# A change to a kernel

A Trainium2 kernel in raw Bass. Each change is traced through the code before it is run; then its result is given, and at the end why.

## The inputs

From the reference program:

~~~python
D_MODEL = 1024
BATCH = 1
SEQ = 512
DEPTH = 2
GRID_W = 64
CTX_LEN = 256
N_MIXERS = 2
GLA_HEADS = 4
GLA_DK = D_MODEL // 2
GLA_DV = D_MODEL
GLA_DK_HEAD = GLA_DK // GLA_HEADS
GLA_DV_HEAD = GLA_DV // GLA_HEADS
GLA_LOW_RANK = 16
GLA_GATE_NORM = 16.0
GLA_CHUNK = 64
ROPE_BASE = 10000.0
NA_HEADS = 16
NA_HEAD_DIM = D_MODEL // NA_HEADS
NA_KH = 8
NA_KW = 16
D_FF = 2816
CONV_W = 3
EPS = 1e-6
MLA_HEADS = 8
QK_NOPE_DIM = 64
QK_ROPE_DIM = 32
QK_HEAD_DIM = QK_NOPE_DIM + QK_ROPE_DIM
V_HEAD_DIM = 64
Q_LORA_RANK = 384
KV_LORA_RANK = 256
ROPE_THETA = 10000.0
Q_BLOCK = 128
RWKV_HEAD_DIM = 64
RWKV_HEADS = 4
RWKV_WIDTH = RWKV_HEADS * RWKV_HEAD_DIM
DECAY_LORA = 64
AAA_LORA = 64
GATE_LORA = 128
MV_LORA = 32
GN_EPS = 64e-5
CONV_WIDTH = 256
CONV_K = 3
D_FF_2 = 4 * D_MODEL
N_BRANCH = 3
NORM_EPS = 1e-6
GATE_COLS = N_BRANCH * D_MODEL
MLA_COLS = Q_LORA_RANK + KV_LORA_RANK + QK_ROPE_DIM
RWKV_COLS = 3 * RWKV_WIDTH + DECAY_LORA + AAA_LORA + GATE_LORA
def setup_inputs(seed=0):
    out = dict(first_inputs(seed))
    for name, value in second_inputs(seed + 1).items():
        if name != "x":
            out[name + "_2"] = value
    return out
def setup_inputs(seed=0):
    import zlib
    import numpy as np
    out = dict(_drawn_inputs(seed))
    spreads = {}
    factors = {'norm1_g': 4.235,
     'norm2_g': 4.04,
     'ffn_conv_b': 6.329,
     'gla_a_b': 3.822,
     'gla_norm_g': 7.955,
     'na_rpb': 8.0,
     'mla_q_a_norm_2': 8.0,
     'mla_kv_a_norm_2': 6.423,
     'mla_q_norm_2': 8.0,
     'mla_k_norm_2': 8.0,
     'rwkv_w2_2': 5.763,
     'rwkv_a0_2': 4.202,
     'rwkv_k_k_2': 2.858,
     'rwkv_k_a_2': 2.706,
     'rwkv_ln_w_2': 3.156,
     'rwkv_ln_b_2': 8.0,
     'rwkv_v_mu_2': 3.514,
     'rwkv_v0_2': 7.405}
    for name, (base, spread) in spreads.items():
        noise = np.random.default_rng([zlib.crc32(name.encode()), seed]).standard_normal(out[name].shape)
        drawn = base * np.exp(spread * noise) if base else spread * noise
        out[name] = __import__('jax').numpy.asarray(drawn.astype(out[name].dtype))
    for name, factor in factors.items():
        out[name] = (out[name] * factor).astype(out[name].dtype)
    return out
~~~

## The kernel

This version passes the check below. Parts that the changes do not touch are left out, as marked.

~~~python
import numpy as np
import concourse.bass as bass
import concourse.mybir as mybir
F32 = mybir.dt.float32
I32 = mybir.dt.int32
FR = mybir.dt.float32r
ALU = mybir.AluOpType
ACT = mybir.ActivationFunctionType
AX = mybir.AxisListType
D = 1024
TL, TC = 512, 256
TA = TL + TC
# ... lines 13 to 27 left out
    at, out = 0, {}
# ... lines 29 to 36 left out
    at, out = 0, {}
# ... lines 38 to 51 left out
    def at(self, *key):
        if not key or key[0] is None:
            return None, 0
        if not self.sem:
            return None, 0
        return self.sem[key[0]], self.count[key]
# ... lines 58 to 63 left out
    def then_inc(self, sem, by):
        return self
class Port:
# ... lines 67 to 69 left out
    def up(self, name, *key):
        by = 16 if self.name == "sp" else 1
        assert self.ev.maker.setdefault(name, self.name) == self.name, name
        n = self.n[name] = self.n.get(name, 0) + by
        if key or name not in self.ev.count:
            if self.ev.sem:
                assert n <= self.ev.count[(name,) + key], (name, key)
            else:
                self.ev.count[(name,) + key] = n
        if self.name != "sp":
            self.own = (name, n)
        return self.ev.sem.get(name), by
    def wait_ge(self, sem, n):
        if sem is None or n <= self.seen.get(sem.name, 0):
            return
        self.seen[sem.name] = n
        if self.eng is not None:
            self.eng.wait_ge(sem, n)
# ... lines 88 to 102 left out
    def f(self, o, i, func, bias=0.0, scale=1.0, total=None):
        self.behind()
        return self.eng.activation(o, i, func, bias=bias, scale=scale, accum_out=total) if self.eng else Nothing()
# ... lines 106 to 119 left out
    def cp(self, o, i):
        self.behind()
        return self.eng.tensor_copy(o, i) if self.eng else Nothing()
# ... lines 123 to 145 left out
    for _ in gen:
# ... lines 147 to 150 left out
    def take(self, *key):
        b = self.ids[self.i % len(self.ids)]
        self.i += 1
        self.ev.bank[key] = (b, self.size)
        before = []
        for j in range(b, b + self.size):
            if self.freed.get(j) not in before:
                before.append(self.freed.get(j))
            self.freed[j] = key
        return self.PS[:, 512 * b:512 * (b + self.size)], [x for x in before if x]
def program(nc, T, out, ctx):
    ev = Events()
    at = ev.at
# ... lines 164 to 206 left out
    LAT, CTX, LOW = (TC, TL), (0, TC), (0, TL)
# ... lines 208 to 210 left out
        o, _ = VS[name]
# ... lines 212 to 221 left out
    def banks(ids, size=1):
        return Banks(ev, PS, ids, size, turn["freed"])
    def psum(*key):
        b, size = ev.bank.get(key, (0, 1))
        return PS[:, 512 * b:512 * (b + size)]
# ... lines 227 to 229 left out
        before = turn["used"].get(i)
# ... lines 231 to 255 left out
    class Split:
# ... lines 257 to 267 left out
        def act(self, act, upto):
            for j in range(self.made["act"], min(upto, len(self.specs))):
# ... lines 270 to 273 left out
                act.f(self.view(j, 0), raw((self.name, j), nk * cw), ACT.Copy).then_inc(*act.up("w_hi", self.name, j))
# ... lines 275 to 303 left out
    def emptied(pe, before):
        for x in before:
            pe.wait_ge(*at(*x))
    def square_act(act, st, n, s, seg, z):
        t0, tn = seg
        if n == 0:
            act.f(acc[:, t0:t0 + tn], X[:, n, t0:t0 + tn], ACT.Square, scale=1 / 32).then_inc(*act.up("sq", st, n, s))
        else:
            act.f(sqt[z][:, 0:tn], X[:, n, t0:t0 + tn], ACT.Square, scale=1 / 32).then_inc(*act.up("sq", st, n, s))
    def square_add(e, name, st, n, s, seg, z):
        t0, tn = seg
# ... lines 315 to 327 left out
        for s, (t0, tn) in enumerate(segs):
# ... lines 329 to 334 left out
        for s, (t0, tn) in enumerate(segs):
# ... lines 336 to 355 left out
    def norm_dve(dve, st, segs, gain, shift, lo):
        late, z = [], 0
        def low():
# ... lines 359 to 363 left out
            if shift is not None:
                dve.stt(lo_, y, shift(k, s), hi_.bitcast(F32), ALU.add, ALU.subtract).then_inc(*dve.up("nl", st, k, s))
            else:
                dve.tt(lo_, y, hi_.bitcast(F32), ALU.subtract).then_inc(*dve.up("nl", st, k, s))
# ... lines 368 to 379 left out
    def norm_act(act, st, segs, shift, hi):
        z = 0
        for k in range(8):
            for s, (t0, tn) in enumerate(segs):
# ... lines 384 to 389 left out
                else:
                    act.f(o, y, ACT.Copy).then_inc(*act.up("nh", st, k, s))
# ... lines 392 to 423 left out
    def ada_act(act, i, g0, g1):
        for g in range(g0, g1):
# ... lines 426 to 431 left out
            act.f(arow_[:, :], psum("ada_row", i, g), ACT.Copy).then_inc(*act.up("ada_row", i, g))
# ... lines 433 to 458 left out
    QK = [ga(2 * TA).rearrange("p (w t) -> p w t", w=2) for _ in range(2)]
# ... lines 460 to 471 left out
    S = [[ga(256), ga(256)], [ga(256), ga(256)]]
# ... lines 473 to 505 left out
        for _ in levels(0):
# ... lines 507 to 551 left out
    def gla_sp(sp):
# ... lines 553 to 558 left out
        def project(h):
            stream(sp, ("g_qk", h), ("gla_in_full", "g_full", h, 1, 1), [(W, 0, 8, h * 128, 128), (W, 0, 8, 512 + h * 128, 128)])
            stream(sp, ("g_v", h), ("gla_in_full", "gv_full", h, 5), [(W, 0, 8, 1024 + h * 256, 256)])
# ... lines 562 to 571 left out
    def gla_pe(pe):
        rg = banks(range(8))
# ... lines 574 to 578 left out
        for s, (t0, tn) in enumerate(LC):
# ... lines 580 to 585 left out
        cur = {"rg": rg}
        def project(h):
            wq, wk = slot(("g_qk", h), (8, 128), (8, 128))
            pe.wait_ge(*loaded("g_qk", h))
            for q, wt in enumerate((wq, wk)):
                for s, (t0, tn) in enumerate((CTX, LAT)):
                    o, before = cur["rg"].take("gla_made", "g_in", h, q, s)
                    emptied(pe, before)
                    for k in range(8):
                        t = pe.mm(o[:, 0:tn], wt[:, k, :], H[:, k, t0:t0 + tn], k == 0, k == 7)
                        if k == 7:
                            t.then_inc(*pe.up("gla_in_full", "g_full", h, q, s))
                        if k % 4 == 3:
                            yield
                    yield
                o, before = cur["rg"].take("roped", "rope_u", h, q)
                emptied(pe, before)
                pe.wait_ge(*at("gla_made", "g_in", h, q, 1))
                pe.wait_ge(*at("ld_perm_g"))
                pe.mm(o, permg, QK[h % 2][:, q, TC:TA], True, True).then_inc(*pe.up("gla_in_full", "rope_full", h, q))
                yield
                yield
                yield
            wv, = slot(("g_v", h), (8, 256))
            pe.wait_ge(*loaded("g_v", h))
            for c in range(6):
                o, before = cur["rg"].take("gla_made", "g_v", h, c)
                emptied(pe, before)
                for k in range(8):
                    t = pe.mm(o[:, 0:256], H[:, k, c * 128:c * 128 + 128], wv[:, k, :], k == 0, k == 7)
                t.then_inc(*pe.up("gla_in_full", "gv_full", h, c))
                yield
                yield
# ... lines 619 to 772 left out
        for part, _ in enumerate(gla_run(levels, chunks, inputs, project, gates, ready, back, finish, lambda i, a, b: ada_pe(pe, cur["rg"], i, a, b))):
            cur["rg"] = (banks([6, 7]), banks(range(8)))[part]
        pe.end("gla")
    def gla_act(act):
# ... lines 777 to 790 left out
        def project(h):
            z = h % 2
            for q, scl in enumerate((128 ** -0.5, 1.0)):
                for s, (t0, tn) in enumerate((CTX, LAT)):
                    yield
                    yield
                    act.wait_ge(*at("gla_in_full", "g_full", h, q, s))
                    if h >= 2:
                        act.wait_ge(*at("o_full", h - 2, 0, 5))
                    act.f(QK[z][:, q, t0:t0 + tn], psum("gla_made", "g_in", h, q, s)[:, 0:tn], ACT.Copy,
                          scale=scl).then_inc(*act.up("gla_made", "g_in", h, q, s))
                    yield
                yield
                yield
                yield
            for c in range(6):
                yield
                act.wait_ge(*at("gla_in_full", "gv_full", h, c))
                act.f(VB[z][:, c, :], psum("gla_made", "g_v", h, c)[:, 0:256], ACT.Copy).then_inc(*act.up("gla_made", "g_v", h, c))
                yield
# ... lines 811 to 818 left out
        def gates(h):
# ... lines 820 to 823 left out
            act.f(z2, z2, ACT.Exp, scale=-1.0).then_inc(*act.up("decay_exp", "l0"))
            act.f(z2, z2, ACT.Ln, bias=1.0).then_inc(*act.up("decay_exp", "l0", h))
            z = h % 2
            for d in (1, 0):
# ... lines 828 to 835 left out
                act.f(qe(h, d), B2[z][:, d, :], ACT.Exp, scale=sgn).then_inc(*act.up("decay_exp", "qe", h, d))
                act.f(EL[z][:, d, :], B2[z][:, d, :].rearrange("p (c s) -> p c s", s=CH)[:, :, lst], ACT.Exp,
                      scale=sgn).then_inc(*act.up("decay_exp", "el", h, d))
                act.f(kd(h, d), kd(h, d), ACT.Exp, scale=-sgn).then_inc(*act.up("decay_exp", "kde", h, d))
# ... lines 840 to 844 left out
        def back(h):
            for n, c in enumerate(back_order):
                yield
                if n < 5:
# ... lines 849 to 851 left out
                    act.f(KT[1][n % 2], psum("kt", h, 1, n)[:, 0:128], ACT.Copy).then_inc(*act.up("kt", h, 1, n))
                yield
                if n:
                    cs = slice(c * CH, c * CH + CH)
                    act.wait_ge(*at("o_full", h, 1, n))
                    act.f(O[:, 2 * h:2 * h + 2, cs], psum("o_b", h, n)[:, 0:256].rearrange("p (e t) -> p e t", e=2),
                          ACT.Copy).then_inc(*act.up("o_b", h, n))
                yield
        def levels(k):
            for l in range(LEV + 2):
                if l < LEV:
# ... lines 863 to 865 left out
                    act.f(D_[:, :, 0:hs], D_[:, :, 0:hs], ACT.Exp, scale=-1 / 16).then_inc(*act.up("ex"))
                    act.f(D_[:, :, hs:], D_[:, :, hs:], ACT.Exp, scale=1 / 16).then_inc(*act.up("ex", k, l))
                yield
        def chunks(k):
            h, seg = g_items[k]
            def key(x):
                c = 2 * seg + x
                if c < 5:
# ... lines 874 to 877 left out
                    act.f(KT[0][i % 2], psum("kt", h, 0, c)[:, 0:128], ACT.Copy).then_inc(*act.up("kt", h, 0, c))
# ... lines 879 to 886 left out
        def finish(h):
            for e_ in range(2):
# ... lines 889 to 892 left out
                act.f(hq[e_], O[:, 2 * h + e_, :], ACT.Square, scale=1 / 16).then_inc(*act.up("gla_gated", "fn_sq", h, e_))
            for n, (j, s) in enumerate(f_parts):
# ... lines 895 to 902 left out
                act.f(rtmp[:, 0:tn], psum("gla_normed", "gu", h, j, s)[:, 0:tn], ACT.Tanh, scale=0.5).then_inc(
# ... lines 904 to 913 left out
    def gla_dve(dve):
# ... lines 915 to 925 left out
        for s, (t0, tn) in enumerate(LC):
            dve.wait_ge(*at("decay_full", "t1_full", s))
            dve.cp(T1[0:32, t0:t0 + tn], psum("t1", s)[0:32, 0:tn]).then_inc(*dve.up("t1", s))
        def project(h):
            for q in range(2):
                x = QK[h % 2][:, q, TC:TA]
                for _ in range(6):
                    yield
                yield
                dve.wait_ge(*at("gla_in_full", "rope_full", h, q))
                dve.wait_ge(*at("ld_sin_g"))
                dve.tt(rtmp, psum("roped", "rope_u", h, q), sing, ALU.mult).then_inc(*dve.up("roped", "rope_u", h, q))
                yield
                dve.wait_ge(*at("rope_c", h, q))
                dve.tt(x, x, rtmp, ALU.add).then_inc(*dve.up("roped", "rope", h, q))
                yield
            for c in range(12):
                yield
# ... lines 944 to 980 left out
        def back(h):
            for n, c in enumerate(back_order):
                yield
                yield
                if n < 5:
                    o = psum("st", h, 1, n)[:, 0:256]
                    dve.wait_ge(*at("st_full", h, 1, n))
                    if n == 0:
                        if h:
                            dve.wait_ge(*at("o_full", h - 1, 1, 5))
                        dve.cp(S[1][1], o).then_inc(*dve.up("st", h, 1, n))
# ... lines 992 to 997 left out
        def levels(k):
            h, seg = g_items[k]
            z = h % 2
            b2, qk = B2[z], QK[z]
            for l in range(LEV + 2):
# ... lines 1003 to 1012 left out
                if 1 <= l <= LEV:
# ... lines 1014 to 1019 left out
                    dve.tt(v(KQ[m % 4]), v(qk[:, :, 256 * seg:256 * seg + 256]),
                           Dl[j % 2].rearrange("p (d n s) -> p d n s", d=2, s=2 * hs)[:, :, :, hs:], ALU.mult).then_inc(*dve.up("kq_v", k, j))
                yield
        def chunks(k):
# ... lines 1024 to 1036 left out
            def outputs(x):
# ... lines 1038 to 1041 left out
                if c == 1:
                    dve.cp(ov, src).then_inc(*dve.up("o_f", k, x))
# ... lines 1044 to 1046 left out
                if c < 5:
                    o = psum("st", h, 0, c)[:, 0:256]
                    dve.wait_ge(*at("st_full", h, 0, c))
                    if c == 0:
                        dve.cp(S[0][1], o).then_inc(*dve.up("st", h, 0, c))
# ... lines 1052 to 1092 left out
        run(gla_run(levels, chunks, inputs, project, gates, ready, back, finish, lambda i, a, b: ada_dve(dve, i, a, b)))
        dve.end("gla")
    def gla_pool(pool):
        for n in range(1, 8):
            square_add(pool, "ss_p", "g", n, 1, CTX, 1)
        def project(h):
            for q in range(2):
                x = QK[h % 2][:, q, TC:TA]
                for _ in range(7):
                    yield
                pool.wait_ge(*at("gla_in_full", "rope_full", h, q))
                pool.wait_ge(*at("ld_cos_g"))
                pool.tt(x, x, cosg, ALU.mult).then_inc(*pool.up("rope_c", h, q))
                yield
                yield
            for c in range(12):
                yield
# ... lines 1110 to 1129 left out
        def levels(k):
            h, seg = g_items[k]
            qk = QK[h % 2]
            for l in range(LEV + 2):
                if l < LEV:
# ... lines 1135 to 1140 left out
                    kq_ = bass.AP(qk.tensor, qk.offset + TA + 256 * seg, [list(qk.ap[0]), [-TA, 2], [2 * hs, 128 // hs], [1, hs]])
# ... lines 1142 to 1153 left out
        run(gla_run(levels, chunks, inputs, project, gates, ready, back, finish, ada))
# ... lines 1155 to 1169 left out
        for what, f0, n, nk in ffn_groups(i):
# ... lines 1171 to 1199 left out
        if what in ("out", "down"):
# ... lines 1201 to 1208 left out
    def ffn_pe(pe, i):
        st, segs, rg, split = f"f{i}", ffn_segs(i), banks(range(8)), ffn_split(i)
        for j, (what, f0, n, nk) in enumerate(ffn_groups(i)):
# ... lines 1212 to 1214 left out
            src, ready = {"out": (lambda k, t0, tn: mix_at(i, k, t0, tn), lambda k, s: ("mix_lo", i, k, s)),
                          "down": (Gs, lambda k, s: ("g_lo", st, f0 + k, s))}.get(
                              what, (Hs, lambda k, s: ("nl", st, k, s)))
# ... lines 1218 to 1222 left out
    def ffn_act(act, i):
        st, segs, split = f"f{i}", ffn_segs(i), ffn_split(i)
        act.after("gla" if i == 0 else "na")
        split.act(act, 1)
        for k in range(8):
            for s, (t0, tn) in enumerate(segs):
                act.f(mix_at(i, k, t0, tn)[0], o_at(i, k, t0, tn), ACT.Copy).then_inc(*act.up("mix_hi", i, k, s))
        def squares(j, what, f0, n, st2):
            for t in range(2):
                for s, seg in enumerate(segs):
                    act.wait_ge(*at("x", st, what, f0, n + t, s))
                    k, z = n + t, x_squares(i, n + t, s)
                    if st2 == "fin":
# ... lines 1236 to 1238 left out
                        act.f(c, X[:, k, seg[0]:seg[0] + seg[1]], ACT.Square, scale=V("final_g", k)).then_inc(*act.up("sqg", k))
# ... lines 1240 to 1247 left out
        for j, (what, f0, n, nk) in enumerate(ffn_groups(i)):
# ... lines 1249 to 1254 left out
            for t in range(2):
                for s, (t0, tn) in enumerate(segs):
                    f = f0 + n + t
                    c = fac[f % 2][:, t0:t0 + tn]
                    if what == "gate":
# ... lines 1260 to 1262 left out
                        act.f(c, psum(*freed_by(i, j, what, f0, n)(t, s))[:, 0:tn], ACT.Identity, bias=V(f"conv_b{i}", f),
                              scale=V(f"conv_w{i}_1", f)).then_inc(*act.up("cc", st, f, s))
                        act.wait_ge(*at("cv", st, f, s))
                        act.f(c, c, ACT.Silu).then_inc(*act.up("gs", st, f, s))
                    elif what == "value":
# ... lines 1268 to 1270 left out
                        act.f(Gs(n + t, t0, tn)[0], c, ACT.Copy).then_inc(*act.up("g_hi", st, f, s))
            if what == "out":
                squares(j, what, f0, n, st)
            elif what == "down" and f0 == 16:
                squares(j, what, f0, n, "na" if i == 0 else "fin")
# ... lines 1276 to 1282 left out
    def ffn_dve(dve, i):
        st, segs, split = f"f{i}", ffn_segs(i), ffn_split(i)
        dve.after("gla" if i == 0 else "na")
# ... lines 1286 to 1291 left out
        for j, (what, f0, n, nk) in enumerate(ffn_groups(i)):
# ... lines 1293 to 1321 left out
    def ffn_pool(pool, i):
        st, segs = f"f{i}", ffn_segs(i)
        for st2 in (st, "na" if i == 0 else "fin"):
# ... lines 1325 to 1334 left out
    QT, KTt = [naa(TL) for _ in range(2)], [naa(TA) for _ in range(2)]
    VX = [naa(9 * 128).rearrange("p (c e) -> p c e", c=9) for _ in range(2)]
    Pm = [naa(1024).rearrange("p (h t) -> p h t", h=2) for _ in range(2)]
    PT = [naa(1024).rearrange("p (h c t) -> p h c t", h=2, c=4) for _ in range(2)]
# ... lines 1339 to 1343 left out
    NQK = (("q", 0, LAT), ("k", 1, LAT), ("k", 2, CTX))
# ... lines 1345 to 1349 left out
    def na_turns(project, spread, scores, flip, values):
        run(project(0))
        scores(0)
        for it, (tl, m) in enumerate(na_work):
            if m == 0:
                bg = project(tl + 1) if tl < 7 else iter(())
# ... lines 1356 to 1359 left out
            next(bg, None)
            flip(it)
            next(bg, None)
            next(bg, None)
            values(it)
    def idle(*a):
        pass
    def na_sp(sp):
        W = T["na_w_qkv"][0]
        todo = [(p, tl) for tl in range(8) for p in ("qk", "v")]
        def fetch():
            if todo:
                p, tl = todo.pop(0)
                stream(sp, ("na" + p, tl), ("na_lo", p, tl), [(W, 0, 8, tl * 128, 128), (W, 0, 8, 1024 + tl * 128, 128)]
                       if p == "qk" else [(W, 0, 8, 2048 + tl * 128, 128)])
        for _ in range(4):
            fetch()
        def project(tl):
            fetch()
            for _ in range(6):
                yield
            if tl < 7:
                fetch()
            for _ in range(10):
                yield
        def scores(it):
            if it < 3:
                sp.after("f0")
            else:
                sp.wait_ge(*at("na_max", "n_mx", it - 3, 1))
            sp.dma(nbias[it % 3], T["na_bias"][it]).then_inc(*sp.up(f"ld_bias{it % 3}", it))
        na_turns(project, idle, scores, idle, idle)
    def na_pe(pe):
# ... lines 1393 to 1408 stand in the diff
                emptied(pe, before)
                for k in range(8):
                    pe.wait_ge(*at("nl", "na", k, int(t0 == 0)))
                    t = three(o[:, 0:tn], wh, wl, slice(t0, t0 + tn), k)
                    if k == 7:
                        t.then_inc(*pe.up("na_in_full", "n_full", tl, j))
# ... lines 1415 to 1420 stand in the diff
                o, before = cur["rg"].take("na_made", "n_vt", tl, s)
                emptied(pe, before)
                for k in range(8):
                    t = three(o[:, 0:tn], wh, wl, slice(t0, t0 + tn), k)
                    if k == 7:
                        t.then_inc(*pe.up("na_in_full", "nv_full", tl, s))
# ... lines 1427 to 1432 stand in the diff
                pe.wait_ge(*at("na_made", "n_vt", tl, 1))
                for c in range(3):
                    v = V_AT[3 * g + c]
                    t = pe.tr(o[:, c * 128:c * 128 + 128], VT[:, v:v + 128], ident)
                t.then_inc(*pe.up("na_in_full", "nvx_full", tl, g))
                yield
                yield
        def scores(it):
# ... lines 1441 to 1448 stand in the diff
                for hf in range(2):
                    rows = slice(64 * hf, 64 * hf + 64)
                    t = pe.mm(o[:, 512 * hf + c:512 * hf + c + 256], QT[u][rows, m * 128:m * 128 + 128], KTt[u][rows, k0:k0 + 256], True, True)
# ... lines 1452 to 1461 stand in the diff
        def values(it):
            tl, m = na_work[it]
            if m == 0:
                _, before = o_ring.take("na_out", tl, 3)
                emptied(pe, before)
            o = PS[:, 512 * 6 + 128 * m:512 * 6 + 128 * m + 128]
            pe.wait_ge(*at("n_pt", it, 1))
            pe.wait_ge(*at("na_made", "n_vx", tl, 2))
            for j, c in enumerate(NV_OF[m]):
                for hf in range(2):
                    t = pe.mm(o[64 * hf:64 * hf + 64, :], VX[tl % 2][:, c, 64 * hf:64 * hf + 64], PT[it % 2][:, hf, j, :], j == 0, j == 3)
            t.then_inc(*pe.up("no_full", it))
        na_turns(project, idle, scores, flip, values)
        pe.end("na")
    def na_act(act):
        act.after("f0")
        def split_act(p, tl):
            o, n = (0, 2048) if p == "qk" else (4096, 1024)
            act.wait_ge(*loaded("na" + p, tl))
            if tl:
                act.wait_ge(*(at("na_in_full", "n_full", tl - 1, 2) if p == "qk" else at("na_in_full", "nv_full", tl - 1, 1)))
            act.f(NF[2][:, o:o + n], raw(("na" + p, tl), n), ACT.Copy).then_inc(*act.up("na_hi", p, tl))
# ... lines 1484 to 1502 stand in the diff
                if tl:
# ... lines 1504 to 1509 stand in the diff
                if tl >= 2:
                    act.wait_ge(*at("no_full", 4 * (tl - 2) + 3))
                act.f(VX[u][:, 3 * g:3 * g + 3, :], psum("na_made", "n_vx", tl, g)[:, 0:384].rearrange("p (c e) -> p c e", c=3),
                      ACT.Copy).then_inc(*act.up("na_made", "n_vx", tl, g))
# ... lines 1514 to 1520 stand in the diff
            for hf in range(2):
                act.f(Pm[z][:, hf, :], o[:, 512 * hf:512 * hf + 512], ACT.Exp, bias=nst[z][:, 2 + hf:3 + hf],
                      total=nst[z][:, 4 + hf:5 + hf]).then_inc(*(act.up("n_ex", it) if hf else act.up("n_ex")))
        na_turns(project, idle, scores, idle, idle)
        act.end("na")
    def na_dve(dve):
        dve.after("f0")
        rstd_dve(dve, "na", LC)
# ... lines 1529 to 1535 stand in the diff
                s = o[:, 512 * hf:512 * hf + 512]
                dve.ttr(s, s, nbias[it % 3][:, 512 * hf:512 * hf + 512], ALU.add, NEG, ALU.max, nst[z][:, hf:hf + 1]).then_inc(*dve.up("na_max", "n_mx", it, hf))
            dve.ts(nst[z][:, 2:4], nst[z][:, 0:2], -1.0, None, ALU.mult, None).then_inc(*dve.up("na_max", "n_mx", it, 2))
        def spread(it):
            z = it % 2
            dve.wait_ge(*at("n_ex", it))
            dve.recip(nst[z][:, 4:6], nst[z][:, 4:6]).then_inc(*dve.up("n_dg"))
            if it >= 2:
                dve.wait_ge(*at("nt_full", it - 2, 1))
            dve.tt(dg[z], bc(ident, 1, 2), bc(nst[z][:, 4:6], 2, 128), ALU.mult).then_inc(*dve.up("n_dg", it))
        def flip(it):
            for hf in range(2):
# ... lines 1548 to 1554 stand in the diff
            o = PS[:, 512 * 6 + 128 * m:512 * 6 + 128 * m + 128].rearrange("p (c r) -> p r c", r=8)
            dve.cp(by_rows(NO[:, tl, :])[:, :, 16 * m:16 * m + 16], o).then_inc(*dve.up("na_out", tl, m))
        na_turns(lambda tl: iter(()), spread, scores, flip, values)
        dve.end("na")
    def na_parts(k, t0, tn):
        return [by_cols(z[:, k, t0:t0 + tn]) if t0 else z[:, k, t0:t0 + tn] for z in (nhh, nhl)]
    def na_pool(pool):
        pool.after("f0")
        def split_pool(p, tl):
            o, n = (0, 2048) if p == "qk" else (4096, 1024)
            hi, lo = NF[2][:, o:o + n], NF[2][:, o + n:o + 2 * n]
            pool.wait_ge(*at("na_hi", p, tl))
            pool.tt(lo, raw(("na" + p, tl), n), hi.bitcast(F32), ALU.subtract).then_inc(*pool.up("na_lo", p, tl))
# ... lines 1568 to 1578 stand in the diff
    r_sum, q_sum = acc[:, TC:TA], rstd[:, TC:TA]
    def final_pe(pe):
        rg = banks(range(4, 8))
        for j, (x, name) in enumerate(((r_sum, ("ss_p", "fin", 7, 0)), (q_sum, ("ssg", 7)))):
            o, before = rg.take("final", "fin_v", j)
            emptied(pe, before)
            pe.wait_ge(*at(*name))
            sums_pe(pe, o, x, 4).then_inc(*pe.up("fin_full", j))
        for j, x in enumerate((r_sum, q_sum)):
            o, before = rg.take(*(("fin_x", 7), ("nx", "h0", 7, 0))[j])
            emptied(pe, before)
            pe.wait_ge(*at("final", "fin_d", j))
            pe.mm(o, ones, x, True, True).then_inc(*pe.up("fin_full", j, "row"))
    def final_dve(dve):
        r, q = rs8[:, 0:4], rs8[:, 4:8]
        dve.wait_ge(*at("fin_full", 0))
# ... lines 1595 to 1605 left out
        for k in range(9):
# ... lines 1607 to 1610 left out
            if k:
                hi, lo = h2_at(k - 1)
                dve.wait_ge(*at("nh", "h0", k - 1, 0))
                dve.tt(lo, like(sqt[(k - 1) % 2], lo), like(hi.bitcast(F32), lo), ALU.subtract).then_inc(*dve.up("nl", "h0", k - 1, 0))
# ... lines 1615 to 1622 left out
    def h2_made(l, k):
        return at("nl", ("h0", "a1")[l], k, 0)
# ... lines 1625 to 1627 left out
    def halve_act(act, n, *key):
        o = ev.slot.get(key, 0) * SLOT + 1024
        act.wait_ge(*loaded(*key))
        act.f(ringr[:, o:o + n], raw(key, n), ACT.Copy).then_inc(*act.up("t_hi", *key))
# ... lines 1632 to 1671 left out
    sa.at = a_at
# ... lines 1673 to 1698 left out
        for it, (p, m) in enumerate(m_work):
# ... lines 1700 to 1791 left out
    def mla_pe(pe, l):
        rg = banks(range(8))
# ... lines 1794 to 1820 left out
        t_ring, p_ring, side_ring = banks(range(6)), banks((0, 2, 4), 2), banks([6, 7])
        cur = {"side": side_ring}
        def front():
            yield 10
            for c in range(5):
                o, before = t_ring.take("mla_made", "ct", l, c)
# ... lines 1827 to 1854 left out
            cur["side"] = banks([4, 5, 7])
        s_ring, o_ring = banks([0, 2], 2), banks([6])
        def pair(p):
            for w in range(2):
                for hd in range(2):
                    o, before = cur["side"].take("mla_head", "qk", l, p, w, hd)
# ... lines 1861 to 1866 left out
        def scores(it):
            p, m = m_work[it]
            n = 128 * (m + 1)
            o, before = s_ring.take("m_pt", l, it)
            emptied(pe, before)
            pe.wait_ge(*at("mla_head", "qk", l, p, 1, 1))
# ... lines 1873 to 1884 left out
        def values(it):
            p, m = m_work[it]
            if m == 0:
                _, before = o_ring.take("m_oa", l, p, 3)
# ... lines 1889 to 1896 left out
        class Side:
            def take(self, *key):
                return cur["side"].take(*key)
        def side():
            for j in range(6):
                o, before = cur["side"].take("cv_c", l, j)
# ... lines 1903 to 1910 left out
            yield from merge_pe(pe, Side(), l, 2, 2, YC, ("conv", "yc", l, 1))
# ... lines 1912 to 1919 left out
    def m_in_act(act, l, j):
        act.wait_ge(*loaded("m_in", l, j))
        act.wait_ge(*(at(*last_up(0)) if l else at("pr_full", "f1", j_value(1), 1, 0)))
        act.f(m_hi_at(l, j), raw(("m_in", l, j), 672 * M_CUT[j][1]), ACT.Copy).then_inc(*act.up("t_hi", "m_in", l, j))
# ... lines 1924 to 1928 left out
    def mla_act(act, l):
# ... lines 1930 to 1937 left out
        def front():
# ... lines 1939 to 1943 left out
            for t in M_ORDER:
                act.wait_ge(*at("mla_in", "mi", l, t, 1))
                act.f(jq[:, 0:384], M1q[:, t, :], ACT.Square, scale=384 ** -0.5, total=ss8[:, t:t + 1]).then_inc(*act.up("mla_made", "m_sq"))
                act.f(jq[:, 384:640], M1k[:, t, 0:256], ACT.Square, scale=1 / 16, total=ss8[:, 4 + t:5 + t]).then_inc(*act.up("mla_made", "m_sq"))
                act.f(jq[:, 640:672], M1k[:, t, 256:288], ACT.Square, scale=96 ** -0.5, total=pe4[:, t:t + 1]).then_inc(*act.up("mla_made", "m_sq", l, t))
# ... lines 1949 to 1951 left out
            for c in range(5):
                act.wait_ge(*at("mla_in_full", "ct_full", l, c))
                act.f(cT[c], psum("mla_made", "ct", l, c), ACT.Identity, scale=V(f"q_a_norm{l}", c) if c < 3 else V(f"kv_a_norm{l}", c - 3)).then_inc(
                    *act.up("mla_made", "ct", l, c))
            yield 5
            for t in range(4):
# ... lines 1958 to 1960 left out
                act.f(jq.rearrange("p (b x) -> p b x", b=2), half_heads(psum("mla_in", "qn", l, t)), ACT.Square, scale=96 ** -0.5).then_inc(
# ... lines 1962 to 1964 left out
                act.f(jk[:, 0:512].rearrange("p (h e) -> p h e", h=8), kv[:, :, 0, :], ACT.Square, scale=96 ** -0.5).then_inc(*act.up("mla_made", "k_sq", l, t))
                act.f(MV[:, t, :, :], kv[:, :, 1, :], ACT.Copy).then_inc(*act.up("mla_made", "mv", l, t))
# ... lines 1967 to 1969 left out
        def pair(p):
            for w in range(2):
                for hd in range(2):
# ... lines 1973 to 1975 left out
                    act.f(QKH[p % 2][w][0:96, hd, :], psum("mla_head", "qk", l, p, w, hd)[0:96, :], ACT.Identity,
                          scale=V(f"{'qk'[w]}_norm{l}")[0:96, :]).then_inc(*act.up("mla_head", "qk", l, p, w, hd))
# ... lines 1978 to 1988 left out
        def side():
            for j in range(6):
# ... lines 1991 to 1995 left out
                act.f(CC[j], psum("cv_c", l, j), ACT.Copy).then_inc(*act.up("cv_c", l, j))
# ... lines 1997 to 2002 left out
    def rope_tables(dve):
        a, k, r = rt_[0], rt_[1], rt_[2]
        dve.wait_ge(*at("ld_pos", 1))
        dve.cp(rt_[3][:, 0:4], pos4.bitcast(I32)).then_inc(*dve.up("rt"))
# ... lines 2007 to 2033 left out
    def mla_dve(dve, l):
# ... lines 2035 to 2037 left out
        def front():
            rope_gains(dve, l)
            for t in M_ORDER:
                dve.wait_ge(*at("mla_in_full", "mi_full", l, t))
                dve.cp(M1q[:, t, :], psum("mla_in", "mi", l, t, 0)[:, 0:384]).then_inc(*dve.up("mla_in", "mi", l, t, 0))
                dve.cp(M1k[:, t, :], psum("mla_in", "mi", l, t, 1)[:, 0:288]).then_inc(*dve.up("mla_in", "mi", l, t, 1))
# ... lines 2044 to 2098 left out
        def flip(it):
# ... lines 2100 to 2103 left out
            dve.cp(MPT[it % 2][:, :, 0:n], psum("m_pt", l, it).rearrange("p (h t) -> p h t", h=2)[:, :, 0:n]).then_inc(*dve.up("m_pt", l, it))
        def values(it):
            p, m = m_work[it]
            dve.wait_ge(*at("mo_att", l, it))
            dve.cp(OA[:, p, 128 * m:128 * m + 128], PS[:, 512 * 6 + 128 * m:512 * 6 + 128 * m + 128]).then_inc(*dve.up("m_oa", l, p, m))
# ... lines 2109 to 2149 left out
    ra.at = s_base + 8 * TL
# ... lines 2151 to 2202 left out
        o_, _ = CS["cmf"]
# ... lines 2204 to 2216 left out
        rg = banks(range(8))
# ... lines 2218 to 2401 left out
        rg = turn["rg8"] = banks(range(8))
# ... lines 2403 to 2412 left out
    def rw_act(act, l):
        halve_act(act, 1024, "rw", l, 0)
        act.after(f"m{l}")
        for n in range(8):
# ... lines 2417 to 2419 left out
            act.f(C[:, n, 1:513], psum("rw_made", "r_c", l, n), ACT.Copy).then_inc(*act.up("rw_made", "r_c", l, n))
        if l:
            halve_act(act, 256, "rv1")
            act.wait_ge(*at("rw_in_full", "xv_full"))
            act.f(xv[0:32, 1:513], psum("rw_made", "xv")[0:32, :], ACT.Copy).then_inc(*act.up("rw_made", "xv"))
        halve_act(act, 1024, "mg", l, 0, 0)
        def chain():
# ... lines 2427 to 2430 left out
            for n in range(2):
                for j in range(3):
# ... lines 2433 to 2436 left out
                    else:
                        act.f(g_[:, n, :], o, ACT.Copy).then_inc(*act.up("rw_made", "wag", l, n, j))
# ... lines 2439 to 2453 left out
            for n in range(2):
# ... lines 2455 to 2457 left out
                act.f(EC[:, n, :, 1:129], d4, ACT.Exp, scale=-KAP).then_inc(*act.up("rw_made", "ec"))
                act.f(EC[:, n, :, 0], lastc, ACT.Exp, scale=KAP / 2).then_inc(*act.up("rw_made", "ec"))
                act.f(EN[:, n, :], Dm[:, n, :], ACT.Exp, scale=KAP).then_inc(*act.up("rw_made", "ec"))
                act.f(wm[:, n, :], lastc, ACT.Exp, scale=-KAP / 2).then_inc(*act.up("rw_made", "ec", l, n))
            yield
            yield
            for j, dst in enumerate((vt, bt, ktk)):
                for n in range(2):
                    act.wait_ge(*at("rw_in_full", "tr_full", l, j, n))
                    act.f(dst[:, :, n * 128:n * 128 + 128], psum("rw_made", "tr_in", l, j, n).rearrange("p (c f) -> p c f", c=4),
                          ACT.Copy).then_inc(*act.up("rw_made", "tr_in", l, j, n))
            yield
        def loop(n):
            hp = slice(2 * n, 2 * n + 2)
            for c in range(4):
                for _ in range(5):
                    yield
                for step in range(4):
                    yield
                    if step < 3:
# ... lines 2478 to 2483 left out
                        act.f(N[:, hp, :], h2_(psum("rw_copied", "N_a", l, n, c, step)), ACT.Copy).then_inc(*act.up("rw_copied", "N_a", l, n, c, step))
# ... lines 2485 to 2487 left out
                act.f(Xm[:, hp, :], h2_(psum("rw_copied", "X0", l, n, c)), ACT.Copy).then_inc(*act.up("rw_copied", "X0", l, n, c))
                yield
                for lv in range(1, 4):
                    yield
                    if lv < 3:
                        act.wait_ge(*at("rw_inverse_full", "Wt_full", l, n, c, lv))
                        act.f(Wt[:, hp, :], h2_(psum("rw_copied", "Wt", l, n, c, lv)), ACT.Copy).then_inc(*act.up("rw_copied", "Wt", l, n, c, lv))
# ... lines 2495 to 2499 left out
                act.f(U[:, n * 128:n * 128 + 128], psum("rw_copied", "U", l, n, c)[:, 0:128], ACT.Copy).then_inc(*act.up("rw_copied", "U", l, n, c))
# ... lines 2501 to 2504 left out
                act.f(yT[:, n, cs], psum("rw_copied", "yT", l, n, c)[:, 0:128], ACT.Copy).then_inc(*act.up("rw_copied", "yT", l, n, c))
                yield
        rw_turns(chain(), loop, merge_act(act, l, 0))
        for n in range(2):
            act.wait_ge(*at("rw_normed", "ym", l, n))
            act.f(rtm[n], yT[:, n, :], ACT.Square, scale=1 / 8).then_inc(*act.up("rw_made", "y_sq", l, n))
    def rw_dve(dve, l):
# ... lines 2512 to 2517 left out
        def chain():
# ... lines 2519 to 2521 left out
            if l == 0:
                dve.cp(vfirst[:, :].rearrange("p (k t) -> p k t", k=2), rv).then_inc(*dve.up("rw_in", "vf"))
# ... lines 2524 to 2569 left out
        def loop(n):
            hp, hds = slice(2 * n, 2 * n + 2), (2 * n, 2 * n + 1)
            dve.wait_ge(*at("rw_made", "tr_in", l, 2, 1))
            for c in range(4):
# ... lines 2574 to 2588 left out
                for step in range(4):
                    yield
                    if step < 2:
# ... lines 2592 to 2594 left out
                        dve.cp(Nt[:, hp, :], h2_(psum("rw_power", "Nt_v", l, n, c, step))).then_inc(*dve.up("rw_power", "Nt_v", l, n, c, step))
# ... lines 2596 to 2600 left out
                for hd in hds:
                    dve.wait_ge(*at("rw_inverse_full", "Rs_full", l, c, hd))
                    dve.cp(Rs[:, hd * 64:hd * 64 + 64], psum("rw_inverse", "Rs", l, c, hd)[:, 0:64]).then_inc(*dve.up("rw_inverse", "Rs", l, c, hd))
                yield
                for lv in range(1, 4):
                    yield
                    dve.wait_ge(*at("rw_inverse_full", "Wb_full", l, n, c, lv))
                    dve.cp(Wb[:, hp, :], h2_(psum("rw_inverse", "Wb", l, n, c, lv))).then_inc(*dve.up("rw_inverse", "Wb", l, n, c, lv))
# ... lines 2609 to 2659 left out
        for what, q, n in q_groups():
# ... lines 2661 to 2680 left out
        rg, split = turn["rg8"], q_split(l)
        for j, (what, q, n) in enumerate(q_groups()):
# ... lines 2683 to 2703 left out
    def tail_act(act, l):
# ... lines 2705 to 2709 left out
        for j, (what, q, n) in enumerate(q_groups()):
# ... lines 2711 to 2716 left out
            for t in range(2):
# ... lines 2718 to 2720 left out
                if what == "gate":
# ... lines 2722 to 2725 left out
                    act.f(mh[:, k, :], MG[k], ACT.Copy).then_inc(*act.up("merge_made", "q_mh", l, k))
# ... lines 2727 to 2755 left out
        for j, (what, q, n) in enumerate(q_groups()):
# ... lines 2757 to 2860 left out
        turn.update(freed={}, slot=0, used={})
# ... lines 2862 to 3001 left out
~~~

## The check

Each version is built for the chip and then run in the instruction-level simulator with its race detector on. The run must end, and the outputs must be finite and agree with the reference within bounds. A version can fail by a data race, a semaphore race, a deadlock, NaN or inf, wrong values, a read of memory that it has not written, or a refusal by the build. The simulator fills memory that was never written with NaN and refuses most reads of bytes that still belong to an earlier tile.

## Change 1, to the kernel above

~~~diff
--- before.py
+++ after.py
@@ -1393,16 +1393,15 @@
         rg = banks(range(8))
         rstd_pe(pe, rg, "na", LC, ("ss_p", "ss_p"))
         rows_pe(pe, rg, "na", LC)
-        s_ring, t_ring, o_ring = banks([0, 2], 2), banks([4, 5]), banks([6])
+        s_ring, o_ring = banks([0, 2], 2), banks([6])
         cur = {"rg": rg}
         w8 = lambda o, n: NF[2][:, o:o + n].rearrange("p (k c) -> p k c", k=8)
         def three(o, wh, wl, c, k):
             pe.mm(o, wh[:, k, :], nhh[:, k, c], k == 0, False)
             pe.mm(o, wh[:, k, :], nhl[:, k, c], False, False)
             return pe.mm(o, wl[:, k, :], nhh[:, k, c], False, k == 7)
-        def project(tl):
-            pe.wait_ge(*at("na_lo", "qk", tl))
-            for what, j, (t0, tn) in NQK:
+        def qk(tl, parts):
+            for what, j, (t0, tn) in parts:
                 o_ = 0 if what == "q" else 1024
                 wh, wl = w8(o_, 1024), w8(2048 + o_, 1024)
                 o, before = cur["rg"].take("na_made", "n_in", tl, j)
@@ -1415,6 +1414,9 @@
                     if k == 3:
                         yield
                 yield
+        def project(tl):
+            pe.wait_ge(*at("na_lo", "qk", tl))
+            yield from qk(tl, NQK[:2])
             wh, wl = w8(4096, 1024), w8(5120, 1024)
             pe.wait_ge(*at("na_lo", "v", tl))
             for s, (t0, tn) in enumerate(LC):
@@ -1427,6 +1429,7 @@
                     if k == 3:
                         yield
                 yield
+            yield from qk(tl, NQK[2:])
             for g in range(3):
                 o, before = cur["rg"].take("na_made", "n_vx", tl, g)
                 emptied(pe, before)
@@ -1441,8 +1444,8 @@
             tl, m = na_work[it]
             u = tl % 2
             if it == 0:
-                cur["rg"] = banks([7])
-            o, before = s_ring.take("n_ex", it)
+                cur["rg"] = banks([4, 5, 7])
+            o, before = s_ring.take("n_pt", it, 1)
             emptied(pe, before)
             pe.wait_ge(*at("na_made", "n_in", tl, 2))
             for c, k0 in ((0, TC + NKEY[m]), (256, 0)):
@@ -1452,10 +1455,9 @@
             t.then_inc(*pe.up("ns_full", it))
         def flip(it):
             z = it % 2
+            pe.wait_ge(*at("n_dg", it))
             for hf in range(2):
-                o, before = t_ring.take("n_pt", it, hf)
-                emptied(pe, before)
-                pe.wait_ge(*at("n_dg", it))
+                o = psum("n_pt", it, 1)[:, 512 * hf:512 * hf + 512]
                 for c in range(4):
                     t = pe.mm(o[:, c * 128:c * 128 + 128], Pm[z][:, hf, c * 128:c * 128 + 128], dg[z][:, hf, :], True, True)
                 t.then_inc(*pe.up("nt_full", it, hf))
@@ -1484,19 +1486,19 @@
         rstd_act(act, "na", LC)
         split_act("qk", 0)
         norm_act(act, "na", LC, ada_gain(1, 0, f_col)[1], na_parts)
+        def qk(tl, what, j, t0, tn):
+            yield
+            act.wait_ge(*at("na_in_full", "n_full", tl, j))
+            if tl >= 2:
+                act.wait_ge(*at("ns_full", 4 * (tl - 2) + 3))
+            act.f(QT[tl % 2] if what == "q" else KTt[tl % 2][:, t0:t0 + tn], psum("na_made", "n_in", tl, j)[:, 0:tn], ACT.Copy,
+                  scale=64 ** -0.5 if what == "q" else 1.0).then_inc(*act.up("na_made", "n_in", tl, j))
+            yield
         def project(tl):
             u = tl % 2
             split_act("v", tl)
-            for what, j, (t0, tn) in NQK:
-                yield
-                dst = QT[u] if what == "q" else KTt[u][:, t0:t0 + tn]
-                act.wait_ge(*at("na_in_full", "n_full", tl, j))
-                if tl >= 2:
-                    act.wait_ge(*at("ns_full", 4 * (tl - 2) + 3))
-                act.f(dst, psum("na_made", "n_in", tl, j)[:, 0:tn], ACT.Copy, scale=64 ** -0.5 if what == "q" else 1.0).then_inc(*act.up("na_made", "n_in", tl, j))
-                yield
-            if tl < 7:
-                split_act("qk", tl + 1)
+            for what, j, (t0, tn) in NQK[:2]:
+                yield from qk(tl, what, j, t0, tn)
             for s, (t0, tn) in enumerate(LC):
                 yield
                 act.wait_ge(*at("na_in_full", "nv_full", tl, s))
@@ -1504,6 +1506,10 @@
                     act.wait_ge(*at("na_in_full", "nvx_full", tl - 1, 2))
                 act.f(VT[:, t0:t0 + tn], psum("na_made", "n_vt", tl, s)[:, 0:tn], ACT.Copy).then_inc(*act.up("na_made", "n_vt", tl, s))
                 yield
+            what, j, (t0, tn) = NQK[2]
+            yield from qk(tl, what, j, t0, tn)
+            if tl < 7:
+                split_act("qk", tl + 1)
             for g in range(3):
                 yield
                 act.wait_ge(*at("na_in_full", "nvx_full", tl, g))
@@ -1514,7 +1520,7 @@
                 yield
         def scores(it):
             z = it % 2
-            o = psum("n_ex", it)
+            o = psum("n_pt", it, 1)
             act.wait_ge(*at("na_max", "n_mx", it, 2))
             if it >= 2:
                 act.wait_ge(*at("nt_full", it - 2, 1))
@@ -1529,7 +1535,7 @@
         norm_dve(dve, "na", LC, *ada_gain(1, 0, f_col), na_parts)
         def scores(it):
             z = it % 2
-            o = psum("n_ex", it)
+            o = psum("n_pt", it, 1)
             dve.wait_ge(*at("ns_full", it))
             dve.wait_ge(*at(f"ld_bias{it % 3}", it))
             for hf in range(2):
@@ -1548,7 +1554,7 @@
                 dve.wait_ge(*at("nt_full", it, hf))
                 if it >= 2:
                     dve.wait_ge(*at("no_full", it - 2))
-                dve.cp(PT[it % 2][:, hf, :, :], psum("n_pt", it, hf).rearrange("p (c t) -> p c t", c=4)).then_inc(*dve.up("n_pt", it, hf))
+                dve.cp(PT[it % 2][:, hf, :, :], psum("n_pt", it, 1)[:, 512 * hf:512 * hf + 512].rearrange("p (c t) -> p c t", c=4)).then_inc(*dve.up("n_pt", it, hf))
         def values(it):
             tl, m = na_work[it]
             dve.wait_ge(*at("no_full", it))
@@ -1568,11 +1574,11 @@
         split_pool("qk", 0)
         def project(tl):
             split_pool("v", tl)
-            for _ in range(6):
+            for _ in range(10):
                 yield
             if tl < 7:
                 split_pool("qk", tl + 1)
-            for _ in range(10):
+            for _ in range(6):
                 yield
         na_turns(project, idle, idle, idle, idle)
         pool.end("na")
~~~

### Trace

1. Hunks in order.
 - PE setup: `t_ring` on banks 4 and 5 is removed; `s_ring` keeps pairs 0-1 and 2-3, and `o_ring` keeps bank 6.
 - PE `qk(tl, parts)` is split from `project`, whose order becomes n_in 0, n_in 1, n_vt 0, n_vt 1, n_in 2, n_vx 0..2.
 - PE `scores`: the side ring becomes banks 4, 5, 7, and the score key becomes `("n_pt", it, 1)`.
 - PE `flip`: the `take` and `emptied` go. The output is the score pair of the same item, behind `n_dg`.
 - ACT: a `qk` helper, the same new order, and `split_act("qk", tl + 1)` after n_in 2. Its scores use the new key.
 - DVE: the scores and flip operands use the new key.
 - Pool: `split_pool("qk", tl + 1)` moves from 6 to 10 yields.

2. Yield counts. PE before: three qk parts at 2, two v parts at 2, three vx parts at 2, so 6+4+6 = 16. After: 4+4+2+6 = 16. ACT gives the same 16. Pool gives 10+6 = 16. ACT's `split_act("qk")` runs after 4+4+2 = 10 yields, and Pool's follows 10 yields. SP keeps 6+10. The middle of `na_turns` (1356-1359) is left out, but totals and the vx positions (yields 11 to 16) are unchanged. By the end of yield 10, all n_in and n_vt parts are issued both before and after.

3. Does `flip` overwrite scores still in use? For it=0 the pair is banks 0-1. DVE writes scores in place (`n_mx` 0, 1), and ACT waits `na_max` for it and reads both halves with Exp. Its second Exp raises `n_ex` with key it. DVE `spread` waits `at("n_ex", it)`, then raises `n_dg` with key it. PE flip now waits `at("n_dg", it)` before its first matmul of either half. The Exp reads and the DVE max accesses are therefore complete, being ancestors of `n_dg`. This overwrite is ordered.

4. Can PE's hf=1 flip collide with DVE evacuating hf=0? The slices are `512 * hf`, so banks 0 and 1 for it=0, and 2 and 3 for it=1. DVE waits `nt_full` for its own half, and PE is then only in the other bank. The four 128-column matmuls of a half each start and stop alone. As the Trainium skill's PSUM page explains, a starting matmul clears written-bits over the bank and leaves data, so with no accumulation across them nothing is lost.

5. Is the pair released too early? `take("n_pt", it, 1)` records size 2 and sets `freed` on both banks to `("n_pt", it, 1)`. DVE raises `n_pt` for (it, 0) and then (it, 1), and the PE wait is on the later count. At it=2, banks 0-1 wait for `n_pt` (0,1). At it=3, banks 2-3 wait for (1,1). At it=31 the wait is on (29,1). DVE's count for hf=1 is reached only after the hf=0 copy's increment has been added too. ACT's Exp reads are covered through `n_ex` and `n_dg`.

6. Does that longer hold form a cycle? If scores(it+1) comes before flip(it), it waits n_pt(it-1,1), produced by DVE flip(it-1), which needs nt_full(it-1,1). PE issues that in the preceding turn, before scores(it+1). DVE flip(it-1) also needs `no_full` of it-3, older still. For it+1=1 the pair 2-3 is held only by users from before the scores. No cycle arises here, even if the unseen lines place scores elsewhere between turns.

7. Side ring. `project(0)` runs on eight banks before scores(0), which then switches to 4, 5, 7. `turn["freed"]` is shared, so project(1)'s takes wait for whichever na_made keys last held 4, 5 and 7. In tile 1: n_in0 takes 4, n_in1 takes 5, n_vt0 takes 7, n_vt1 takes 4 after n_in0, n_in2 takes 5, n_vx0 takes 7, and so on. ACT makes those in the same order. Since `flip` no longer writes 4 or 5 and `values` uses only 6, nothing else is in these banks.

8. Moved counts. `scores` waits `n_in, tl, 2`. It now follows n_in 0, 1 and n_vt 0, 1 in `na_made`, so its count covers QT and both parts of KTt. `pe.wait_ge(*at("na_made", "n_vt", tl, 1))` guards VT directly; n_in 2 is not needed for the transposes. ACT's VT write keeps its wait on `nvx_full` of tl-1.

9. Weights in the single `NF[2]`. The qk part is 0:4096 (hi 0:2048, lo 2048:4096), v is 4096:6144. PE reads qk weights for n_in 2 after the v parts. Could tile tl+1's split overwrite them? `split_act("qk", tl+1)` waits `at("na_in_full", "n_full", tl, 2)`, the count of the last k=7 matmul of the moved part. ACT would hang if it stayed at its old place, since n_full 2 sits behind n_vt takes; the diff moved it past n_in 2. Pool's lo write waits `na_hi`, so it follows. The v split waits nv_full (tl-1, 1), untouched.

10. Could ACT and PE lock within a project? PE n_in2 takes a bank released by n_in1, made at ACT before either n_vt. PE n_vx0 waits n_vt 1 and n_vt0's bank. ACT n_vt 0 waits `nv_full` and the previous tile's nvx_full. Before n_vx 0, ACT's split waits for n_full 2 and the next load; PE has already issued n_full 2. The `emptied` waits in tile 1 reach back three takes, looser than the single bank before.

11. SP. Its second fetch in project(tl), v(tl+2), comes at yield 6, while Pool's `na_lo` for qk(tl+1) now comes at 10. Does that fetch need it? The slot count stands in left-out lines. Four fetches precede all splitting; with four slots, v(tl+2) reuses the slot of v(tl), whose `na_lo` comes at Pool's project start, and qk(tl+3) reuses qk(tl+1), finished in the previous project. With only three slots v(tl+2) would wait for qk(tl+1), and bias DMAs behind it on SP could starve DVE scores. The printed lines do not show three, so this remains a residual risk.

12. Shapes and legality. `psum("n_pt", it, 1)` is [128, 1024], and each slice is 512 wide and rearranged c=4 by 128. DVE reads PSUM into SBUF; PE writes fp32 within one bank. The ACT destination expression parses as `QT[...]` for q, else the KTt slice, as the old `dst`. An unset bank in a counting pass would give a 512-wide default, but the PE program's place in that pass is left out; the old code sliced the same way for scores.

13. Leftovers. No printed reader of `psum("n_ex", ...)` remains after ACT and DVE are changed; the semaphore `n_ex` is still raised and awaited. Pm's reuse keeps `nt_full` it-2, and dg's the same. PT's reuse keeps `no_full` it-2. QT and KTt reuse keep `ns_full` 4(tl-2)+3.

14. Weighing. The riskiest new access is the transpose-scaling matmul writing into the live score pair; `pe.wait_ge(*at("n_dg", it))` before both halves closes it, and `n_pt` (it, 1) closes reuse. The qk weight reuse is closed by the n_full (tl, 2) wait together with the moved split. What remains is the unseen slot count of the load ring. The forecast is a pass.

Verdict before the run: it passes the check (chance of passing: 88 in 100).

### Result

The version failed with a data race.

~~~text
RaceCondition: Single-core race (core 0)
READ(na_l_61) without proper synchronization with prior op WRITE(na_l_61) which is DVE instruction #900, but this READ is only synchronized with DVE instructions through #899.
Prior Instruction I-27941 : DVE TensorScalarPtr wait:S[nl]>=31 out=[dt.float32r@na_l_61_set+5376:[[6144, 128], [1, 256]]] in=[dt.float32@NBt_set+2048:[[2560, 128], [1, 256]], dt.float32@MODt_set+111:[[192, 128], [1, 1]], dt.float32@na_h_60_set+5376:[[6144, 128], [1, 256]]] op0=AluOpType.add reverse0=False op1=AluOpType.subtract reverse1=False apply_transpose=False is_tensor_scalar_addr=False is_scalar_tensor_tensor=True is_tensor_tensor_scan=False negate_second_output=False  update:S[nl]++1
Current Instruction I-7734 :  PE Matmult out=[dt.float32@PS_set+3584:[[4096, 128], [1, 256]]] in=[dt.float32r@na_l_61_set+5376:[[6144, 128], [1, 256]], dt.float32r@na_w_62_set+4992:[[6144, 128], [1, 128]]] start_tensor_calc=False stop_tensor_calc=False tile_size=(128, 128) tile_position=(0, 0) 
~~~

## Trying a fix

PE reads `na_l_61` at 5376 = 7*768, width 256: the CTX part of `nhl` at k 7. Its weights sit at 4992 = 4096 + 7*128, the high v weights, so it is the `n_vt` matmul for CTX. DVE #900 writes those bytes and raises `nl`. The v loop never waits for `nl`. Formerly `n_in` 2 ran first and waited for CTX at every k. `yield from qk(tl, NQK[:2])` leaves only the two LAT parts ahead, whose last wait is `nl` for k 7, segment 0; in k-major, segment-minor order that is #899, one short. The v loop must carry its own wait before its first read of each k. Placing it there keeps the new order; moving `n_in` 2 back would undo it. No other printed reader lost this cover.

~~~diff
--- before.py
+++ after.py
@@ -1424,4 +1424,5 @@
                 emptied(pe, before)
                 for k in range(8):
+                    pe.wait_ge(*at("nl", "na", k, int(t0 == 0)))
                     t = three(o[:, 0:tn], wh, wl, slice(t0, t0 + tn), k)
                     if k == 7:
~~~

The CTX v part now waits for `nl` at k 7, segment 1, before both `nhh` and `nhl` are read, so DVE #900 is ordered. `wait_ge` drops counts already seen, so later tiles add no wait. The old `n_in` 2 waited for the same count at this early place, behind a norm that needs nothing from these matmuls, so no cycle is expected. The unseen load-ring slot count and a second race hidden behind the first remain the risks, both small. Chance of passing: 90 in 100.

The patched version deadlocked.

~~~text
DeadlockException: Deadlock detected!
simulate(): machine quiescent with 40 timeline(s) still parked — deadlock:
  Core 0: PL waits for ACT, ACT waits for DVE, DVE waits for SP, SP waits for PL.
  Core 0: PL is stuck at I-33473 (EventSemaphore, just before kernel.py:108): na_hi (Sem172) is 4 and must be >= 5. ACT I-22003 (Activation, kernel.py:105) would add 1, but comes 6 instructions after I-21994, where ACT is stuck; 11 more instructions 
~~~

### A second try, on top of the first

The first try's race is no longer reported; a deadlock that it hid now shows, the risk of step 11. The message, cut at its end, has Pool waiting for `na_hi` 5. ACT raises that count in the order qk 0, v 0, qk 1, v 1, qk 2, so Pool stands at `split_pool("qk", 2)` in `project(1)`. SP fetches v 3 at its yield 6 there. A load ring of three slots, likely from this ring of waits, makes that fetch need Pool's `na_lo` for qk 2. The bias DMAs stand behind it; DVE scores wait for them, ACT waits for DVE, and its split of qk 2 comes only after yield 10. The change moved ACT's and Pool's splits to 10 but left SP at 6. SP must move too; moving the splits back would break the new order.

~~~diff
--- before.py
+++ after.py
@@ -1377,9 +1377,9 @@
         def project(tl):
             fetch()
-            for _ in range(6):
+            for _ in range(10):
                 yield
             if tl < 7:
                 fetch()
-            for _ in range(10):
+            for _ in range(6):
                 yield
         def scores(it):
~~~

SP now fetches v(tl+2) after 10 yields, beside Pool's and ACT's splits of qk(tl+1), as all three once stood at 6. Biases wanted by earlier scores are issued before it, and the split needs PE's `n_in` 2, issued by yield 10, and the load of its slot, fetched earlier. The total stays 16 and the fetch order is unchanged; v(tl+2) is still fetched before its project. The slot count is inferred, and a later race may yet be hidden, so some risk stays. Chance of passing: 90 in 100.

The patched version passed the check.

The pass confirms both halves together, though not on a chip: the wait closes the race and the later SP fetch ends the deadlock. Three load slots stay an inference from the ring of waits, since the lines that set their number are left out. The second try's "moving the splits back would break the new order" is unproven, as no printed line or run shows it. This is a cure; it gives up four yields of early fetch for v and keeps the new order. The `nl` wait adds a real wait only for segment 1 at k 7.

## Why change 1 failed

Two rules decide. A read of another engine's write, with no barrier between them, needs a wait whose count covers that very write; an earlier segment's count of the same k does not. The moved loop had borrowed its cover from the third n_in part, which used to precede it. The Trainium skill's architecture page says the same: engines run independently, and unsynchronised access to the same memory is a real hazard. A chip could multiply stale bytes into V; not run there.

The second rule concerns in-order queues. A fetch that waits for a load slot holds back every DMA issued behind it, so it may not come before the turn in which that slot's last reader can run, if that reader depends on one of those DMAs. Before the change, SP's second fetch and both splits stood after the same six yields, and nothing needed by the splits was queued behind the fetch.

The trace in hindsight. No step visited the operands `nhh` and `nhl` of the moved n_vt loop. Step 8, headed "Moved counts", followed `n_in`, `n_vt` and VT. Step 9 followed only the weights in `NF[2]`. Both took the activations as ready. Listing which parts still precede n_vt, both LAT, would have shown the gap.

Step 9 also gives no sound ground for saying ACT "would hang" with the old split place. By step 7's own banks, n_in 2 of tile 1 takes bank 5, freed by n_in 1, which ACT makes before that split, and n_vt 1 takes bank 4, freed by n_in 0. No cycle follows from those takes; the order of the turns in lines 1356-1359 is not printed.

Step 11 found the second fault and left it as a residual risk. The first try's deadlock fits its three-slot case, and the patched version moves the fetch to 10 yields. Step 2 had already noted "SP keeps 6+10" beside splits that moved; that mismatch was reason to move SP or to settle the slot count first. Step 14 is false in saying that only the slot count remained: the missing `nl` cover was open too.

To carry over. When blocks of matmuls on one queue are reordered, list for every operand of the block moved earlier the waits it inherited from blocks that used to precede it, by segment as well as by k, and check that a count covering that segment's last write is still awaited. When the step that frees a load slot moves later, move the fetch that reuses the slot with it, or show that nothing queued behind that fetch is needed first.
